# A change to a kernel

A Trainium2 kernel in Tile. Each change is traced through the code before it is run; then its result is given, and at the end why.

## The inputs

From the reference program:

~~~python
D_MODEL = 1024
BATCH = 1
SEQ = 512
DEPTH = 2
DEC_BATCH = 8
DEC_SEQ = 8
PAST_LEN = 2048
PAGE_SIZE = 128
HEAD_DIM = 64
NSA_HEADS = 4
NSA_KV_HEADS = 2
NSA_GROUP = NSA_HEADS // NSA_KV_HEADS
NSA_BLOCK = 64
NSA_TOPK = 16
NSA_WINDOW = 512
Q_BLOCK = 128
NUM_BUCKETS = 32
MAX_DISTANCE = 128
CONV_CH = D_MODEL // 4
CONV_WIDTH = 31
RET_HEADS = 4
RET_W = RET_HEADS * HEAD_DIM
RET_CHUNK = 64
ROPE_BASE = 10000.0
GDN_HEADS = 4
GDN_W = GDN_HEADS * HEAD_DIM
GDN_CONV = 4
GDN_CHUNK = 64
D_FF = 2816
FFN_CONV = 3
N_BRANCH = 4
BRANCH_W = NSA_HEADS * HEAD_DIM
EPS = 1e-6
NEG_INF = -1e30
IN_SPLITS = (NSA_HEADS * HEAD_DIM, 6 * NSA_KV_HEADS * HEAD_DIM, 3 * NSA_HEADS, 2 * CONV_CH, 4 * RET_W, 4 * GDN_W + 2 * GDN_HEADS, N_BRANCH * D_MODEL)
IN_COLS = sum(IN_SPLITS)
kernel_name = "hybrid_nsa_conv_retention_gdn_step"
_first_inputs = setup_inputs
_narrow_inputs = setup_inputs
~~~

The reference program's inputs, by name, type and shape:

~~~text
x_prompt: float32 [1, 512, 1024]
x_sample: float32 [8, 8, 1024]
cache_nsa_kv: float32 [160, 2, 128, 4, 2, 64]
cache_nsa_win: float32 [2, 8, 512, 2, 2, 64]
state_conv: float32 [2, 8, 30, 256]
state_ret: float32 [2, 8, 4, 64, 64]
state_gdn_conv: float32 [2, 8, 3, 768]
state_gdn: float32 [2, 8, 4, 64, 64]
state_ffn_conv: float32 [2, 8, 2, 2816]
page_table: int32 [8, 16]
c_prompt: float32 [1, 1024]
c_sample: float32 [8, 1024]
w_ada: float32 [2, 1024, 6144]
b_ada: float32 [2, 6144]
norms: float32 [2, 4, 1024]
w_in: float32 [2, 1024, 7700]
cmp_pool: float32 [2, 2, 64]
cmp_pe: float32 [2, 2, 64, 64]
rel_bias: float32 [32, 4]
conv_dw: float32 [2, 31, 256]
conv_dw_b: float32 [2, 256]
conv_ln_g: float32 [2, 256]
conv_ln_b: float32 [2, 256]
ret_gn: float32 [2, 256]
gdn_conv_w: float32 [2, 4, 768]
gdn_A_log: float32 [2, 4]
gdn_dt_bias: float32 [2, 4]
gdn_norm: float32 [2, 64]
w_branch: float32 [2, 4, 256, 1024]
w_out: float32 [2, 1024, 1024]
ffn_up: float32 [2, 1024, 5632]
ffn_dw: float32 [2, 3, 2816]
ffn_down: float32 [2, 2816, 1024]
~~~

## The kernel

This version passes the check below. Parts that the changes do not touch are left out, as marked.

~~~python
import math
from contextlib import ExitStack, contextmanager, nullcontext
import ml_dtypes
import numpy as np
import concourse.bass as bass
import concourse.tile as tile
from concourse import mybir
from concourse.tile_scheduler_rust import get_on_chip_tiles_written_by_instruction as written_tiles
F32 = mybir.dt.float32
F32R = mybir.dt.float32r
I32 = mybir.dt.int32
AF = mybir.ActivationFunctionType
OP = mybir.AluOpType
AX = mybir.AxisListType
PSUM = bass.MemoryType.PSUM
P = 128
D = 1024
KT = D // P
SEQ = 512
DB, DS = 8, 8
SMP = DB * DS
TOK = SEQ + SMP
HALF = TOK // 2
HS = [slice(0, HALF), slice(HALF, TOK)]
DEPTH = 2
HD = 64
PAST = 2048
PAGE = 128
NPAGE = PAST // PAGE
WIN = 512
DFF = 2816
FT = DFF // P
CW = 31
NEG = -1e30
EPS = 1e-6
NBUCK = 32
NOUT_ADA = 6 * D // P
NMID = 8
RATE = 0.32
LAG = 1
ADA = [[1, 0] * 16, [1, 0] * 16]
GADA = [8, 0]
GPLAN = [[0] * 2 + [1] * 20 + [2] * 2, [0] * 4 + [1] * 16]
FCH = [(0, 7), (7, 14), (14, 22)]
def _t5_bucket(dist):
    n = np.maximum(dist, 0)
    exact = NBUCK // 2
    v = np.log(np.maximum(n, 1).astype(np.float32) / np.float32(exact)) / np.float32(math.log(128 / exact)) * np.float32(NBUCK - exact)
    large = exact + v.astype(np.float32).astype(np.int32)
    return np.where(n < exact, n, np.minimum(large, NBUCK - 1))
# ... lines 51 to 78 left out
M_UCV, M_RQ, M_RK, M_RG, M_NQ, M_KS, M_KW, M_GQ, M_GZ, M_MG = 0, 4, 6, 8, 10, 12, 13, 14, 20, 22
NTR = 54
TMW = 788
T_KC, T_VC, T_VS, T_VW, T_RV, T_NGT, T_GA, T_GB = 0, 128, 256, 384, 512, 768, 780, 784
def _heads(a):
    t = np.zeros((DEPTH, P, 5, 4), np.float32)
    t[:, :, :4] = a[:, None, None]
    t[:, :64, 4, :2] = a[:, None, :2]
    t[:, 64:, 4, :2] = a[:, None, 2:]
    return t.reshape(DEPTH, P, 20)
def _lay(inp):
# ... lines 90 to 110 left out
    par = [
# ... lines 112 to 117 left out
        np.tile(f["gdn_norm"], (1, 2))[:, :, None],
# ... lines 119 to 138 left out
    o["pe"] = c(np.tile(f["cmp_pe"], (1, 1, 1, 2)).reshape(DEPTH, P, P))
# ... lines 140 to 149 left out
PB_ADA, PB_NORM, PB_DWB, PB_LNG, PB_LNB, PB_DW, PB_GN, PB_GW, PB_GDN, PB_FW, PB_AL, PB_DT = np.cumsum(
    [0, 48, 32, 2, 2, 2, 62, 2, 24, 1, 66, 20])
NPAR = 281
class Kern:
    def __init__(self, ctx, tc, ap, depth=DEPTH, dbg=None, mixers=True):
        self.ctx, self.tc, self.nc, self.ap = ctx, tc, tc.nc, ap
        self.depth, self.dbg, self.mixers = depth, dbg, mixers
        pool = lambda name, bufs, **k: ctx.enter_context(tc.tile_pool(name=name, bufs=bufs, **k))
        self.cp = pool("cp", 1)
        self.sp = pool("sp", 2)
        self.wp = pool("wp", 2)
        self.bp = pool("bp", 1)
# ... lines 162 to 169 left out
    def const(self, name, shape=None):
        a = self.ap[name]
        t = self.cp.tile(list(a.shape), F32, name=name)
        self.nc.sync.dma_start(t, a)
        return t
    @contextmanager
    def phase(self, name, psum=False):
        prev = self.cur, self.cps
        with ExitStack() as st:
            self.cur = st.enter_context(self.tc.tile_pool(name=name, bufs=1, reuse_waits="tile"))
            if psum:
                self.cps = st.enter_context(self.tc.tile_pool(name=name + "_ps", bufs=1, space=PSUM, reuse_waits="tile"))
            yield
        self.cur, self.cps = prev
    def ps(self, tag, bufs=1):
        return self.cps.tile([P, 512], F32, tag=tag, name=tag, bufs=bufs)
    def pt(self, name, shape=(TOK,), dt=F32, bufs=1, tag=None):
        return self.cur.tile([P] + list(shape), dt, tag=tag or name, name=name, bufs=bufs)
    def acc_tile(self, name):
        return [self.xp.tile([P, HALF], F32, tag="acc", name=name, bufs=3)]
    def hv(self, name):
        return self.sp.tile([P, HALF], F32, tag="hv", name=name, bufs=6)
    def order_allocs(self):
        info = mybir.DependencyInfo(mybir.DependencyClass.NoSync, mybir.DependencyReason.SCHED_ONLY)
        seen, last = set(), {}
        for i in self.nc.cur_bb.bb.instructions:
            for t in written_tiles(i):
                if t.name in seen:
                    continue
                seen.add(t.name)
                p = last.get(t.tag)
                if p is not None and p != i.name:
                    self.tc.add_manual_dep(i, p, info, reason="slots in program order")
                last[t.tag] = i.name
    def order_after(self):
        if self.first:
            info = mybir.DependencyInfo(mybir.DependencyClass.NoSync, mybir.DependencyReason.SCHED_ONLY)
            self.tc.add_manual_dep(self.nc.cur_bb.bb.instructions[-1], self.first, info, reason="program order")
        self.first = None
    @contextmanager
    def after_pe(self):
        info = mybir.DependencyInfo(mybir.DependencyClass.NoSync, mybir.DependencyReason.SCHED_ONLY)
        ins = self.nc.cur_bb.bb.instructions
        n = len(ins)
        mark = next(i.name for i in reversed(ins) if isinstance(i, mybir.InstMatmult))
        yield
        for i in self.nc.cur_bb.bb.instructions[n:]:
            if isinstance(i, mybir.InstMatmult):
                self.tc.add_manual_dep(i, mark, info, reason="program order")
    @contextmanager
    def in_one_go(self):
        info = mybir.DependencyInfo(mybir.DependencyClass.NoSync, mybir.DependencyReason.SCHED_ONLY)
        ins = self.nc.cur_bb.bb.instructions
        n = len(ins)
        yield
        first, *rest = [i for i in self.nc.cur_bb.bb.instructions[n:] if isinstance(i, mybir.InstMatmult)]
        for i in rest:
            self.tc.add_manual_dep(i, first.name, info, reason="in one go")
    def copy_late(self, n):
        for dst, src in self.late[:n]:
            self.first = self.nc.cur_bb.bb.instructions[-1].name
            self.nc.sync.dma_start(dst, src)
            self.order_after()
        del self.late[:n]
    def turn(self, out, src, ident, p=0):
        if p:
            self.nc.tensor.matmul(out, src, ident, start=True, stop=True)
        else:
            self.nc.tensor.transpose(out, src, ident)
    def ax(self, name="ax"):
        return self.pa.tile([P, 512], F32, tag="ax", name=name)
    def load_w(self, src, n=KT):
        return self.split_w(src, n, P)
    def split_w(self, src, n, cols, hi=None, lo=None):
        nc = self.nc
        view = lambda t: t[:, :n * cols].rearrange("p (k n) -> p k n", n=cols)
        raw = view(self.raw_tile())
        if hi is None:
            hi, lo = (view(self.wp.tile([P, 1104], F32R, tag=x, name=x, bufs=3)) for x in ("whi", "wlo"))
        with self.tc.high_priority():
            nc.sync.dma_start(raw, src)
            self.order_after()
            nc.scalar.activation(hi, raw, AF.Copy)
            nc.vector.tensor_sub(lo, raw, hi.bitcast(F32))
        return hi, lo
    def fil_tile(self):
        return self.fp.tile([P, 2048], F32, tag="fil", name="fil", bufs=self.fb)
    def filler(self, n=1):
        for _ in range(n):
            if len(self.begun) > 1 or not self.fillers:
                self.filler_end()
            if self.fillers:
                self.begun.append(self.fillers.pop(0)())
    def ada_slot(self, n=None):
        for _ in range(self.ada_plan.pop(0) if self.ada_plan else 0):
            if len(self.ada_begun) > 1 or not self.adas:
                self.ada_end()
            if self.adas:
                self.ada_begun.append(self.adas.pop(0)())
    def ada_end(self):
        if self.ada_begun:
            self.ada_begun.pop(0)()
    def filler_slot(self):
        if self.plan:
            self.filler(self.plan.pop(0))
    def filler_end(self):
        if self.begun:
            self.begun.pop(0)()
    def raw_tile(self):
        return self.wp.tile([P, 1104], F32, tag="raw", name="raw", bufs=2)
    def mm(self, w, acts, half, k0=0, n=None):
# ... lines 281 to 283 left out
        ps = self.pm.tile([P, HALF], F32, tag="mm", name="mm")
# ... lines 285 to 292 left out
    def split(self, src, hi, lo, eng=None):
        nc = self.nc
        nc.scalar.activation(hi, src, AF.Copy)
        (eng or nc.vector).tensor_sub(lo, src, hi.bitcast(F32))
    def ada_init(self):
        nc = self.nc
        c = self.pt("cT", (KT, 32))
        nc.sync.dma_start(c, self.ap["cT"])
        t = self.cp.tile([P, KT, 32], F32, name="csl")
        nc.scalar.activation(t, c, AF.Tanh, scale=0.5)
        nc.vector.scalar_tensor_tensor(t, t, 1.0, c, op0=OP.add, op1=OP.mult)
        nc.vector.tensor_scalar(t, t, 0.5, None, op0=OP.mult)
        self.csil = t
    def ada_piece(self, l, q, k, box, mod, par):
        nc = self.nc
        if self.fbig is None:
            t, aday = self.fil_tile(), self.fp.tile([P, 512], F32, tag="aday", name="aday")
# ... lines 310 to 331 left out
    def mod_scale(self, dst, norm, scale, one):
        self.nc.vector.scalar_tensor_tensor(dst, scale, float(one), norm.unsqueeze(2).to_broadcast([P, KT, 9]),
                                            op0=OP.add, op1=OP.mult)
    def inv_rms(self, srcs, nh, scale, sel, get):
# ... lines 336 to 345 left out
        if len(srcs) == KT:
            info = mybir.DependencyInfo(mybir.DependencyClass.NoSync, mybir.DependencyReason.SCHED_ONLY)
            for i in nc.cur_bb.bb.instructions[k0:]:
                if isinstance(i, mybir.InstMatmult):
                    self.tc.add_manual_dep(i, self.squared, info, reason="program order")
        r = self.sp.tile([P, HALF // 2], F32, tag="thin", name="thin", bufs=1)[:, :w]
# ... lines 352 to 357 left out
    def sq_acc(self, acc, src, k, eng=None):
        nc = self.nc
        if k == 0:
            nc.scalar.activation(acc[0], src, AF.Square)
            return
        s = self.xp.tile([P, HALF], F32, tag="sq", name="sq", bufs=2)
        nc.scalar.activation(s, src, AF.Square)
        if k == KT - 1:
            acc.append(s)
        else:
            (eng or nc.gpsimd).tensor_add(acc[0], acc[0], s)
    @staticmethod
    def bc(m):
        return m[:, :, 1:9].unsqueeze(3).to_broadcast([P, KT, DB, DS])
    def norm_mod(self, half, r, A, B, h):
# ... lines 373 to 375 left out
        if n < HALF:
            u = self.xp.tile([P, KT, SMP], F32, tag="nts", name="nts")
# ... lines 378 to 398 left out
    def sample_cols(self, r, n):
        if n == HALF:
            return None
        t = self.sm("rs")
        self.nc.scalar.activation(t, r[:, n:], AF.Copy)
        return t
    def sm(self, name):
        return self.xp.tile([P, SMP], F32, tag="sm", name=name, bufs=2)
    def resid(self, half, y, r, G, acc):
# ... lines 408 to 410 left out
        if n < HALF:
            u = self.xp.tile([P, KT, SMP], F32, tag="nts", name="rts")
# ... lines 413 to 433 left out
    def row_norm(self, acc, half):
        return self.inv_rms(acc, 1, 1.0 / D, self.sel1, lambda: self.ps("nr", 2))[0]
# ... lines 436 to 446 left out
            def half(ft, j, w, hf):
                p = self.mm(w, h, hf)
                if j:
                    nc.scalar.activation(val[ft][:, HS[hf]], p, AF.Copy)
                elif hf == 0:
                    nc.scalar.activation(gb[ft][:, 2:2 + HALF], p, AF.Copy)
                else:
                    nc.scalar.activation(gb[ft][:, 2 + HALF:2 + SEQ], p[:, :SEQ - HALF], AF.Copy)
                    nc.vector.tensor_copy(gs[ft][:, :, 2:10], p[:, SEQ - HALF:].rearrange("p (b t) -> p b t", b=DB))
# ... lines 456 to 519 left out
    def evac(self, dst, ps, scale=1.0):
        self.nc.scalar.activation(dst, ps, AF.Copy, scale=scale)
    def proj(self, l, m, h, name, scale=1.0, bufs=1):
        w = self.load_w(self.ap["wtr"][l, m])
        t = self.pt(name, bufs=bufs)
        for hf in range(2):
            ps = self.mm(w, h, hf)
            with self.tc.high_priority():
                self.evac(t[:, HS[hf]], ps, scale)
        return t
    def proj_tm(self, l, c0, n, h, dst, extra=None):
# ... lines 531 to 534 left out
        for tt in range(5):
            np_ = P if tt < 4 else SMP
            s = slice(tt * P, tt * P + np_)
            ps = self.pm.tile([P, HALF], F32, tag="mm", name="mmt")
# ... lines 539 to 547 left out
    def gsplit(self, src, n, i):
        hi, lo = (self.mp.tile([P, TOK], F32R, tag="bo", name=x, bufs=8) for x in ("bh", "bl"))
        nc = self.nc
        nc.scalar.activation(hi, src, AF.Copy, scale=0.5)
        nc.vector.scalar_tensor_tensor(lo, src, 0.5, hi.bitcast(F32), op0=OP.mult, op1=OP.subtract)
        if self.dbg and f"d_o{n}" in self.dbg:
            nc.sync.dma_start(self.ap[f"d_o{n}"][:, i], src)
        return hi, lo
    def colsum(self, mat, srcs, hf):
        ps = self.ps("a", 4)
        for i, t in enumerate(srcs):
            self.nc.tensor.matmul(ps[:, :HALF], mat, t[:, HS[hf]], start=i == 0, stop=i == len(srcs) - 1)
        return ps[:, :HALF]
    def silu2(self, z, name, bufs=1):
        t = self.pt(name, bufs=bufs)
        self.nc.scalar.activation(t, z, AF.Tanh, scale=0.5)
        self.nc.vector.scalar_tensor_tensor(t, t, 1.0, z, op0=OP.add, op1=OP.mult)
        return t
# ... lines 566 to 651 left out
    def ctile(self, name):
        a = self.ap[name]
        t = self.pt(name, (a.shape[1],))[:a.shape[0]]
        self.nc.sync.dma_start(t, a)
        return t
    def ctile3(self, name):
        a = self.ap[name]
        t = self.pt(name, a.shape[1:])
        self.nc.sync.dma_start(t, a)
        return t
    def retention(self, l, par, h, rv, qraw, kraw, tick):
# ... lines 663 to 683 left out
        with self.phase("rchunk", True):
            S = [self.pt(f"rS{p}", (HD,)) for p in range(2)]
# ... lines 686 to 743 left out
                    def update(p, S0, add):
                        nc.vector.scalar_tensor_tensor(S0, S0, self.gam[:, 2 + p:3 + p], add, op0=OP.mult, op1=OP.add)
# ... lines 746 to 753 left out
    def hx(hd):
        return 2 * (hd % 2) + hd // 2
    def load_state(self, l, src, tags=("S0", "S1")):
        S0 = []
        for p in range(2):
            t = self.pt("S0", (DB, HD), bufs=1 if tags[0] == "S0" else 2, tag=tags[p])
            self.nc.sync.dma_start(t, self.ap[src][l, p])
            S0.append(t)
        return S0
    def on_state(self, out, x, S0, s):
        for e, p in ((0, 0), (1, 1), (0, 1), (1, 0)):
            b, c = 64 * e, 64 * p
            self.nc.tensor.matmul(out[e][c:c + 64, :], x[p][b:b + 64, s], S0[p][b:b + 64].rearrange("p b e -> p (b e)"),
                                  start=True, stop=True)
    def own_state(self, dst, out, mask, add):
        nc = self.nc
        for e in range(2):
            o = out[e].rearrange("p (b d) -> p b d", b=DB)
            nc.vector.tensor_mul(o, o, mask[e].unsqueeze(2).to_broadcast([P, DB, HD]))
            d = dst[:, e * HD:(e + 1) * HD]
            nc.vector.tensor_reduce(d, out[e].rearrange("p (b d) -> p d b", b=DB), axis=AX.X, op=OP.add)
        nc.vector.tensor_add(dst, dst, add)
    def sample_state(self, l, S0, dst, o, att, v, kz, q, mask, update, ps, tags=("vx0", "vx1", "oT")):
# ... lines 777 to 787 left out
        pt = ps[3]()
# ... lines 789 to 791 left out
        vx = []
# ... lines 793 to 804 left out
    def gdn(self, l, par, h, tok, feed):
# ... lines 806 to 837 left out
        ps = self.ax("gcs")
# ... lines 839 to 847 left out
        kdec, be = small("kdec"), small("be")
# ... lines 849 to 897 left out
        with self.phase("gchunk", True):
            lmt = self.pt("lm", (7 * 32,), mybir.dt.bfloat16)
            nc.sync.dma_start(lmt, self.ap["lm"])
            S = [self.pt(f"gS{p}", (HD,)) for p in range(2)]
            HDJ = [0, 2, 1, 3]
            hv = lambda t: t.rearrange("p (h t) -> p h t", h=4)
            state = {}
            def inverse(tt, lane):
# ... lines 906 to 915 left out
                GB = pp()
# ... lines 917 to 955 left out
                def mm32(out, lhsT, rhs, r, c):
                    nc.tensor.matmul(out, lhsT, rhs, start=True, stop=True, tile_position=(32 * r, 32 * c))
                U, X, W, WT = f4("U"), f32("X"), f32("Wc"), f4("W")
# ... lines 959 to 975 left out
                for lv in range(1, nl):
                    end = lv == nl - 1
                    R = f32("R")
# ... lines 979 to 997 left out
                if pr:
# ... lines 999 to 1019 left out
                    R = self.pt("R64", (4, 64))
# ... lines 1021 to 1131 left out
                def update(p, t, add):
                    nc.gpsimd.tensor_mul(t, t, glb[:, p * 8:p * 8 + 8].unsqueeze(2).to_broadcast([P, DB, HD]))
                    nc.vector.tensor_add(t, t, add)
# ... lines 1135 to 1137 left out
            def both(*gs):
                nonlocal due
                for _ in self.turns(*gs):
                    due += RATE
                    while due >= 1:
                        next(feed, None)
                        due -= 1
# ... lines 1145 to 1156 left out
    def bias_tabs(self):
        rb = self.pt("rb", (4,))[:NBUCK]
        self.nc.sync.dma_start(rb, self.ap["rb"])
        return rb, self.ctile("nbA"), self.ctile("nbB")
    def bias_init(self, rb, ta, tb):
        nc = self.nc
        oh, o31, selh, J, msk = ta[:, :384], ta[:, 384:512], ta[:, 512:], tb[:, :P], tb[:, P:]
        ps = self.ps("s", 2)
# ... lines 1165 to 1167 left out
        bd = self.dp.tile([4, 384], F32, name="bias_dram")
        nc.gpsimd.dma_start(bd, w)
        ps = self.ps("s", 2)
# ... lines 1171 to 1182 left out
        ps = self.ps("s", 2)
# ... lines 1184 to 1186 left out
        self.bias = self.dp.tile([P, 1160], F32, name="near_bias")
        nc.gpsimd.dma_start(self.bias, bias)
    def softmax(self, S, negmax, ssum):
        nc = self.nc
        nc.vector.tensor_reduce(negmax, S, AX.X, OP.max, negate=True)
        nc.scalar.activation(S, S, AF.Exp, bias=negmax, accum_out=ssum)
    def nsa(self, l, par, h, tok, cmp, mid, more):
# ... lines 1194 to 1197 left out
        kvc, pool, pl64, pe = cmp
        o = [self.mp.tile([P, TOK], F32, tag="no", name="no", bufs=2) for _ in range(2)]
# ... lines 1200 to 1203 left out
        kn = [self.pt(f"kn{i}", (SMP,)) for i in range(2)]
        vx = self.pt("nvx", (256,))
        bias = self.pt("nb", (1160,))
        nc.sync.dma_start(bias, self.bias)
        nb, nbs = bias[:, :1024].rearrange("p (h n) -> p h n", h=4), bias[:, 1024:]
        S = [self.pt(f"S{G}", (PAST + SMP,)) for G in range(2)]
        self.pgp = self.cur
        with self.phase("nprompt", True):
            def proj(m, smp, scale=1.0):
                w = self.load_w(ap["wtr"][l, m])
                t = self.pt("praw", (SEQ,), bufs=2, tag="E")
                for hf in range(2):
                    ps = self.mm(w, h, hf)
                    n = min(SEQ - HS[hf].start, HALF)
                    with self.tc.high_priority():
                        self.evac(t[:, HS[hf].start:HS[hf].start + n], ps[:, :n], scale)
                        if n < HALF:
                            self.evac(smp, ps[:, n:], scale)
                return t
            q, qs = [], [self.pt(f"qs{g}", (SMP,)) for g in range(2)]
            for g in range(2):
                t = proj(M_NQ + g, qs[g], HD ** -0.5)
                q.append([])
                for c in range(2):
                    hi, lo = (self.pt(f"nqh{c}", (256,), F32R) if not g and x == "h" else
                              self.sp.tile([P, HALF], F32R, tag="hv", name="nq" + x, bufs=6)[:, :256] for x in "hl")
# ... lines 1230 to 1269 left out
    def turns(*gs):
        gs = list(gs)
        while gs:
            for x in list(gs):
                if next(x, gs) is gs:
                    gs.remove(x)
            yield
    def both(self, *gs):
        for _ in self.turns(*gs):
            pass
    def page_init(self):
        nc = self.nc
        n = DB * NPAGE
        self.ix4 = self.cp.tile([P, DEPTH, DB, NPAGE // 4], I32, name="ix4")
        self.ix2 = self.cp.tile([P, DEPTH, DB, NPAGE // 2], I32, name="ix2")
# ... lines 1285 to 1299 left out
    def page_tile(self):
        return self.pgp.tile([P, 512], F32, tag="pg", name="pg", bufs=8)
    def pages(self, dst, src, ix, l, b, j):
        self.nc.gpsimd.indirect_dma_start(out=dst, out_offset=None, in_=self.ap[src],
                                          in_offset=bass.IndirectOffsetOnAxis(ap=ix[:, l, b, j:j + 1], axis=0))
    def cmp_init(self, l):
        nc, ap = self.nc, self.ap
        c = self.bp.tile([P, 156], F32, tag="cpool", name="cpool")
        pool = c[:, :124].rearrange("p (c n) -> p c n", c=2)
        pl64 = c[:, 124:]
        pe = self.bp.tile([P, P], F32, tag="cpe", name="cpe")
# ... lines 1311 to 1313 left out
        kvc = [self.bp.tile([P, 4, P], F32, tag="kvc", name="kvc", bufs=2) for _ in range(2)]
        ps = self.ax("cpe")
# ... lines 1316 to 1318 left out
        for G in range(2):
# ... lines 1320 to 1324 left out
    def cmp_unit(self, l, cmp, G, qd, bp):
        t = self.fil_tile()
        pg = t.rearrange("p (b j n) -> p b j n", b=2, j=4)
        for i in range(2):
            self.pages(t[:, 1024 * i:1024 * i + 1024], "cc", self.ix4, l, 4 * G + 2 * bp + i, qd)
        return lambda: self.cmp_end(cmp, G, qd, bp, pg)
    def cmp_end(self, cmp, G, qd, bp, pg):
        nc = self.nc
        kvc, p4 = cmp[0][G], self.p4
        ps = self.pm.tile([P, HALF], F32, tag="mm", name="cmps")
# ... lines 1335 to 1344 left out
        ps = self.pm.tile([P, HALF], F32, tag="mm", name="cmps")
        for c in range(2):
            for b4 in range(4):
                nc.tensor.matmul(ps[32 * b4:32 * b4 + 32, c * P:(c + 1) * P], self.selkv[:, c], kvc[:, b4], start=True, stop=True,
                                 tile_position=(0, 32 * b4))
        nc.vector.tensor_copy(kvc[:, :2], ps[:, :2 * P].rearrange("p (c n) -> p c n", c=2))
    def nsa_prompt(self, l, q, kT, kva, kvb, gt, nb, pool, pl64, pe, o):
        nc = self.nc
        ps = self.ps("t")
# ... lines 1354 to 1357 left out
        nc.vector.tensor_copy(pc, ps[:, 8:9])
        kw = self.pt("kcw", (P,), tag="Sc")[:, :96]
        nc.gpsimd.memset(kw, 0.0)
        kc = kw[:, 32:64]
        for b in (0, 64):
            nc.vector.tensor_scalar(kc[b:b + 64, b // 8:b // 8 + 8], ps[b:b + 64, :8], pc[b:b + 64], None, op0=OP.add)
        ps = self.ps("t")
        for hd in range(4):
            oo = ps[32 * hd:32 * hd + 32, :P]
            nc.tensor.matmul(oo, pl64[64:], pe[64:], start=True, stop=False, tile_position=(64, 32 * hd))
            for tt in range(4):
                nc.tensor.matmul(oo, pool[:, 1, 30 - 2 * tt:62 - 2 * tt], kva[tt][:, P:], start=False, stop=tt == 3,
                                 tile_position=(0, 32 * hd))
        vc = self.pt("vc", (P,))
        nc.vector.tensor_copy(vc, ps[:, :P])
# ... lines 1373 to 1381 left out
        ps = self.ps("t")
        kch, kcl = self.pt("kch", (96,), F32R), self.pt("kcl", (96,), F32R)
        self.split(kw, kch, kcl)
        for c in range(2):
            for g in range(2):
                for x, ws in zip(q[g][c], ((kch, kcl), (kch,))):
                    for w in ws:
                        nc.tensor.matmul(ps[:64, 256 * c:256 * c + 256], w[:, 32 - 32 * g:96 - 32 * g], x,
                                         start=g == c == 0 and x is q[0][0][0] and w is kch, stop=g == c == 1 and x is q[1][1][1])
        ST = self.pt("ST", (SEQ,), bufs=2, tag="E")[:64]
        self.evac(ST, ps[:64])
        ps = self.ps("t")
# ... lines 1394 to 1411 left out
        ps = self.ps("t")
# ... lines 1413 to 1417 left out
        for i in range(4):
# ... lines 1419 to 1421 left out
            for g in range(2):
                po = self.ps("o")
                qh, ql = (t[:, i % 2 * P:i % 2 * P + P] for t in q[g][i // 2])
                for kv, r in enumerate(rows):
                    hd = 2 * kv + g
                    nc.tensor.matmul(po[r, :P], vc[32 * hd:32 * hd + 32, r], PcT[32 * hd:32 * hd + 32, s],
                                     start=True, stop=False, tile_position=(32 * hd, 64 * kv))
                for br in range(2):
                    kh, kl = kT[br]
                    S2 = self.cps.tile([P, 2, 512], F32, tag="s2", name="s2", bufs=1)
                    S = [S2[:, kv, :nk] for kv in range(2)]
                    with self.in_one_go():
                        for j, (w, x) in enumerate(((qh, kh), (qh, kl), (ql, kh))):
                            for kv in (1, 0):
                                nc.tensor.matmul(S[kv], w[rows[kv]], x[rows[kv], :nk], start=j == 0, stop=j == 2)
                    E = []
                    for kv in range(2):
# ... lines 1439 to 1446 left out
                        nc.vector.tensor_scalar(e[:, :nk], e[:, :nk], ss, gc, op0=OP.mult, op1=OP.mult)
                        E.append(e)
                    ET = []
                    for kv in range(2):
# ... lines 1451 to 1454 left out
                        self.evac(et[:, :nk], pt[:, :nk])
                        ET.append(et)
                    with self.in_one_go():
                        for j in range(i + 1):
                            for kv in (1, 0):
                                nc.tensor.matmul(po[rows[kv], :P], kvb[j][:, P * br + 64 * kv:P * br + 64 * kv + 64],
                                                 ET[kv][:, j * P:(j + 1) * P], start=False, stop=br == 1 and j == i)
                self.evac(o[g][:, s], po[:, :P])
                yield
    def sample_scores(self, l, qd, Ss):
        nc = self.nc
        for G, i in ((0, 0), (0, 1), (0, 2), (0, 3), (1, 0), (1, 1), (1, 2), (1, 3)):
            big = []
            for b4 in range(4):
                pg = self.page_tile().rearrange("p (i a n) -> p i a n", i=2, a=2)
                for t in range(2):
                    self.pages(pg[:, t].rearrange("p a n -> p (a n)"), "ck", self.ix2, l, 4 * G + b4, 2 * i + t)
                big.append(pg)
            yield
            sc = [self.ps("t"), self.ax("sc1")]
            with self.after_pe():
                for kv in range(2):
                    for b4 in range(4):
                        for e in range(2):
                            nc.tensor.matmul(sc[e][32 * b4:32 * b4 + 32, :2 * P],
                                             qd[64 * e:64 * e + 64, kv, 4 * G + b4].rearrange("p a g t -> p (a g t)"),
                                             big[b4][64 * e:64 * e + 64, :, kv], start=kv == 0, stop=kv == 1,
                                             tile_position=(64 * e, 32 * b4))
            for e in range(2):
                self.evac(Ss[G][:, :PAST].rearrange("p (t e n) -> p t e n", e=2, n=P)[:, 2 * i:2 * i + 2, e],
                          sc[e][:, :2 * P].rearrange("p (t n) -> p t n", n=P))
    def nsa_sample(self, l, qb, qd, kn, vx, nbs, gt, kvc, Ss, o, more):
        nc, ap = self.nc, self.ap
        MB, Gm, MB8, WM8, hm, kvm, selO, selT = (self.ctile(x) for x in ("MB", "Gm", "MB8", "WM8", "hmask", "kvm", "selO", "selT"))
        lowc = self.ctile3("low")
        nbn2 = self.pt("nbn", (2 * DB, 8))
        nc.vector.tensor_add(nbn2, MB8.rearrange("p (b j) -> p b j", j=8), nbs[:, P:].unsqueeze(1).to_broadcast([P, 2 * DB, 8]))
        cb = self.pt("cb", (4, 32))
        nc.vector.tensor_copy(cb, MB.rearrange("p (b n) -> p b n", b=4))
        nc.vector.tensor_add(cb[:, :, 30:32], cb[:, :, 30:32], nbs[:, 63:128:64].unsqueeze(1).to_broadcast([P, 4, 2]))
        qs = lambda b: qb[:, b].rearrange("p a g t -> p (a g t)")
        qg = lambda G: qb[:, 4 * G:4 * G + 4].rearrange("p b a g t -> p (b a g t)")
        kept = {}
        def chain(G):
            S, Sw = Ss[G], self.pt("Sw", (TOK,))
            pss = lambda: self.ps("s", 2)
            nbn = nbn2[:, G * DB:(G + 1) * DB]
            kcs = kvc[G][:, 0]
            ps = pss()
            nc.tensor.transpose(ps[:, :P], kcs, self.ident)
            kcT = self.pt("kcT", (P,))
            self.evac(kcT, ps[:, :P])
            ps = pss()
            nc.tensor.matmul(ps[:, :P], qg(G), kcT, start=True, stop=True)
            C = self.pt("C", (4, 32), bufs=2)
            nc.vector.tensor_add(C, ps[:, :P].rearrange("p (b n) -> p b n", b=4), cb)
            st = self.pt("st", (12,), bufs=2)
            Cf = C.rearrange("p b n -> p (b n)")
            self.softmax(Cf, st[:, 0:1], st[:, 1:2])
            nc.vector.reciprocal(st[:, 1:2], st[:, 1:2])
            nc.vector.tensor_scalar(Cf, Cf, st[:, 1:2], None, op0=OP.mult)
            p32 = self.pt("p32", (32,))
            nc.vector.tensor_reduce(p32, C.rearrange("p b n -> p n b"), AX.X, OP.add)
            yield
            sw = pss()
            for b4 in range(4):
                kw = self.page_tile()
                nc.sync.dma_start(kw, ap["kwin"][l, 4 * G + b4])
                nc.tensor.matmul(sw[32 * b4:32 * b4 + 32, :], qs(4 * G + b4), kw, start=True, stop=True, tile_position=(0, 32 * b4))
            self.evac(Sw[:, :WIN], sw)
            nc.vector.tensor_add(Sw[:, :8], Sw[:, :8], WM8)
            nc.vector.tensor_add(Sw[:, WIN - P:WIN], Sw[:, WIN - P:WIN], nbs[:, :P])
            ps = pss()
            nc.tensor.matmul(ps[:, :SMP], qg(G), kn[1], start=True, stop=True)
            nc.vector.tensor_add(Sw[:, WIN:], ps[:, :SMP], nbn.rearrange("p b j -> p (b j)"))
            self.softmax(Sw, st[:, 4:5], st[:, 5:6])
            yield
            ps = pss()
            nc.tensor.matmul(ps[:, :32], Gm, p32, start=True, stop=True)
            sco = self.pt("sco", (30,))
# ... lines 1535 to 1546 left out
            yield
            ps = pss()
            nc.tensor.matmul(ps[:, :12], selT[:, G * P:(G + 1) * P], gt[:SMP, 4], start=True, stop=True)
            gr = self.pt("gr", (12,))
            nc.vector.tensor_mul(gr, ps[:, :12], hm)
            nc.vector.tensor_reduce(st[:, 8:11], gr.rearrange("p (r h) -> p r h", r=3), AX.X, OP.add)
            ps = pss()
            nc.tensor.matmul(ps[:, :SMP], qg(G), kn[0], start=True, stop=True)
            nc.vector.tensor_add(S[:, PAST:], ps[:, :SMP], nbn.rearrange("p b j -> p (b j)"))
            nc.vector.tensor_add(S[:, PAST - P:PAST], S[:, PAST - P:PAST], nbs[:, :P])
            S3 = S[:, :PAST].rearrange("p (n j) -> p n j", j=64)
            nc.vector.tensor_add(S3, S3, rank.unsqueeze(2).to_broadcast([P, 32, 64]))
            self.softmax(S, st[:, 2:3], st[:, 3:4])
            nc.vector.reciprocal(st[:, 3:4], st[:, 3:4])
            nc.vector.reciprocal(st[:, 5:6], st[:, 5:6])
            nc.vector.tensor_mul(st[:, 9:11], st[:, 9:11], st[:, 3:6:2])
            yield
            kept[G] = Cf, Sw, st
        def values(G):
            S, (Cf, Sw, st) = Ss[G], kept[G]
            acc = self.ps("o")
            oa = [acc[:, i * P:(i + 1) * P] for i in range(3)]
            ps = self.ps("t")
            nc.tensor.transpose(ps[:, :P], Cf, self.ident)
            nc.tensor.transpose(ps[:SMP, P:2 * P], S[:, PAST:], self.ident)
            nc.tensor.transpose(ps[:SMP, 2 * P:3 * P], Sw[:, WIN:], self.ident)
            cT = self.pt("cT3", (3, P))
            nc.gpsimd.memset(cT[SMP:, 1:], 0.0)
            self.evac(cT[:, 0], ps[:, :P])
            self.evac(cT[:SMP, 1:], ps[:SMP, P:3 * P].rearrange("p (a n) -> p a n", a=2))
            nc.tensor.matmul(oa[0], cT[:, 0], kvc[G][:, 1], start=True, stop=True)
            nc.tensor.matmul(oa[2], cT[:, 2], vx[:, P:], start=True, stop=False)
            yield
            def load(qi):
                vps = []
                for b4 in range(4):
                    b = 4 * G + b4
                    vp = self.page_tile().rearrange("p (a n) -> p a n", a=4)
                    if qi < 4:
                        self.pages(vp.rearrange("p a n -> p (a n)"), "cv", self.ix4, l, b, qi)
                    else:
                        nc.sync.dma_start(vp, ap["vwin"][l, b].rearrange("(p a) n -> p a n", a=4))
                    vps.append(vp)
                return vps
            order = (4, 0, 1, 2, 3)
            vps = [load(q) for q in order[:G + 1]]
            for i, qi in enumerate(order):
                src = S[:, qi * 512:(qi + 1) * 512] if qi < 4 else Sw[:, :WIN]
                ps = self.ps("t")
                for t in range(4):
                    nc.tensor.transpose(ps[:, t * P:(t + 1) * P], src[:, t::4], self.ident)
                pT = self.pt("pT", (4, P), bufs=2)
                self.evac(pT, ps.rearrange("p (a n) -> p a n", a=4))
                yield
                vp = vps.pop(0)
                with self.after_pe():
                    if i == 1:
                        nc.tensor.matmul(oa[1], cT[:, 1], vx[:, :P], start=True, stop=False)
                    for t in range(4):
                        for b4 in range(4):
                            nc.tensor.matmul(oa[1 if i else 2][32 * b4:32 * b4 + 32], pT[:, t, 32 * b4:32 * b4 + 32], vp[b4][:, t],
                                             start=False, stop=i in (0, 4) and t == 3, tile_position=(0, 32 * b4))
                if i + G + 1 < 5:
                    vps.append(load(order[i + G + 1]))
            os_ = self.pt("os", (P,))
            nc.vector.tensor_scalar(os_, oa[0], st[:, 8:9], None, op0=OP.mult)
            for j in (1, 2):
                nc.vector.scalar_tensor_tensor(os_, oa[j], st[:, 8 + j:9 + j], os_, op0=OP.mult, op1=OP.add)
            nc.vector.tensor_mul(os_, os_, kvm)
            ps = self.ps("s", 2)
            for g in range(2):
                nc.tensor.matmul(ps[:, g * 32:g * 32 + 32], os_, selO[:, g * 32:g * 32 + 32], start=True, stop=True)
                self.evac(o[g][:, SEQ + 32 * G:SEQ + 32 * G + 32], ps[:, g * 32:g * 32 + 32])
            yield
        self.both(chain(0), more)
        self.both(values(0), chain(1), more)
        self.both(values(1), more)
        for _ in more:
            pass
        self.late = [(ap["o_kws"][l, :, :, :WIN - DS], ap["kwin"][l, :, :, DS:]),
                     (ap["o_vws"][l, :, :WIN - DS, :], ap["vwin"][l, :, DS:, :])]
        nc.sync.dma_start(ap["o_kws"][l, :, :, WIN - DS:].rearrange("b p t -> p b t"),
                          kn[1].rearrange("p (b t) -> p b t", b=DB))
        for b in range(DB):
            nc.sync.dma_start(ap["o_vws"][l, b, WIN - DS:, :], vx[DS * b:DS * b + DS, P:])
    def gates(self, l, n, m, h, gts, pace=nullcontext):
        w = self.load_w(self.ap["wtr"][l, M_MG + 8 * n + m])
        for hf in range(2):
            with pace():
                ps = self.mm(w, h, hf)
            self.nc.scalar.activation(gts[hf], ps, AF.Tanh, scale=0.5)
            yield
    def merge_parts(self, l, n, br, h, f, first, m0=0, m1=8, ahead=(), pace=nullcontext):
        nc = self.nc
        for m in range(m0, m1):
            if m < len(ahead):
                gts = ahead[m]
            else:
                gts = [self.mp.tile([P, HALF], F32, tag="gate", name="gate", bufs=3) for _ in range(2)]
# ... lines 1646 to 1648 left out
            for hf in range(2):
# ... lines 1650 to 1654 left out
                else:
                    nc.vector.scalar_tensor_tensor(gm, gm, 1.0, ps, op0=OP.add, op1=OP.mult)
                    nc.gpsimd.tensor_add(fm, fm, gm)
    def merge(self, *args, **kw):
        for _ in self.merge_parts(*args, **kw):
            self.filler_slot()
    def mixing(self, l, par, h, f, cmp):
        nc = self.nc
        tok = self.mp.tile([P, 5, 20], F32, tag="tok", name="tok")
        with self.phase("conv"):
            ys = [self.pt("cvy", bufs=2) for _ in range(2)]
            with self.phase("ret"):
                rv = []
                def put_c(tt, n, o):
# ... lines 1669 to 1675 left out
                    if tt == 4:
# ... lines 1677 to 1680 left out
                        nc.gpsimd.tensor_copy(tok[SMP:, tt, 18:20], tok[SMP:, tt, 16:18])
                    rv.append(t)
                qraw, kraw = ([self.pt(x, bufs=2) for _ in range(2)] for x in ("rqw", "rkw"))
                self.ada_plan = list(ADA[l])
# ... lines 1685 to 1687 left out
                def tick():
                    self.ada_slot()
                    next(taps, None)
# ... lines 1691 to 1698 left out
        with self.phase("gdn"):
# ... lines 1700 to 1703 left out
            def feed():
                self.fbig = None
                self.fillers += self.adas[:GADA[l]]
                del self.adas[:GADA[l]]
                self.plan = list(GPLAN[l])
                for parts in (self.merge_parts(l, 2, ret, h, f, True), self.merge_parts(l, 1, conv, h, f, False, 0, 4)):
                    for _ in parts:
                        self.filler_slot()
                        yield
                while self.begun:
                    self.filler_end()
                self.fbig = fbig
            gdn = self.gdn(l, par, h, tok, feed())
        ahead = []
        def mid():
            self.merge(l, 1, conv, h, f, False, 4)
            self.merge(l, 3, gdn, h, f, False, 0, NMID)
        def more():
            yield from self.merge_parts(l, 3, gdn, h, f, False, NMID, pace=self.after_pe)
            for m in range(4):
                g = self.mp.tile([P, TOK], F32, tag="bo", name="ga", bufs=8)
                ahead.append([g[:, s] for s in HS])
                yield from self.gates(l, 0, m, h, ahead[m], self.after_pe)
        with self.phase("nsa"):
            o = self.nsa(l, par, h, tok, cmp, mid, more())
        nsa = []
        for g in range(2):
            hi, lo = (self.mp.tile([P, TOK], F32R, tag="bo", name=x, bufs=8) for x in ("bh", "bl"))
            self.split(o[g], hi, lo)
            if self.dbg and "d_o0" in self.dbg:
                nc.sync.dma_start(self.ap["d_o0"][:, g], o[g])
            nsa.append((hi, lo))
        self.merge(l, 0, nsa, h, f, False, ahead=ahead)
    def out_proj(self, l, h, f, after):
        nc = self.nc
# ... lines 1739 to 1744 left out
        with self.phase("wout"):
            ws = []
            for hf in range(2):
                acc = self.acc_tile("macc")
                for m in range(8):
                    if hf == 0:
                        ws.append([self.pt(f"w{x}{m}", (KT, P), F32R) for x in "hl"])
                        self.split_w(self.ap["wout"][l, m], KT, P, *ws[m])
                    fm = f[m][:, HS[hf]]
                    self.evac(fm, self.mm(ws[m], h, hf))
                    self.sq_acc(acc, fm, m)
                    if hf and m == LAG:
                        after(0, acc0)
                acc0 = acc
            after(1, acc)
    def x_tiles(self):
        self.xp = self.cur
        self.x3 = self.pt("x", (KT, TOK))
        self.x = [self.x3[:, k] for k in range(KT)]
    def load_x(self, src):
        self.sel1 = self.pt("sel1", (512,))
        self.nc.sync.dma_start(self.sel1, self.ap["sel1"])
        for k in range(KT):
            self.nc.sync.dma_start(self.x[k], src[:, k])
    def layer_init(self, l):
        par = self.sp.tile([P, NPAR], F32, tag="par", name="par")
        self.nc.sync.dma_start(par, self.ap["par"][l])
        mod = self.sp.tile([P, 48, 9], F32, tag="mod", name="mod")
        mul = self.sp.tile([P, 4, KT, 9], F32, tag="mul", name="mul")
        def ada(q, kp, box):
            end = self.ada_piece(l, q, kp, box, mod, par)
            def fin():
                end()
                for i, last, src, one in ((0, 0, 8, 1), (1, 1, 16, 0), (2, 2, 32, 1), (3, 2, 40, 0)):
                    if q == last and kp == KT - 1:
                        self.mod_scale(mul[:, i], par[:, PB_NORM + 8 * i:PB_NORM + 8 * i + 8], mod[:, src:src + 8], one)
            return fin
# ... lines 1782 to 1785 left out
    def layer_cmp(self, l):
        cmp = self.cmp_init(l)
        units = [lambda G=G, qd=qd, bp=bp: self.cmp_unit(l, cmp, G, qd, bp) for G in range(2) for qd in range(4) for bp in range(2)]
        self.fillers += units
        return cmp
    def run(self):
        nc, ap = self.nc, self.ap
        self.eps = self.cp.tile([P, 1], F32, name="eps")
        nc.vector.memset(self.eps, EPS)
        self.ones = self.cp.tile([P, P], F32, name="ones")
        nc.vector.memset(self.ones, 1.0)
        self.h3 = [self.cp.tile([P, KT, TOK], F32R, name=x) for x in ("hh", "hl")]
        h = [tuple(t[:, k] for t in self.h3) for k in range(KT)]
        self.fbig = None
        fbig = self.cp.tile([P, KT * TOK], F32, name="f")
        f = [fbig[:, k * TOK:(k + 1) * TOK] for k in range(KT)]
        self.f3 = fbig.rearrange("p (k t) -> p k t", k=KT)
        xd = self.dp.tile([P, KT, TOK], F32, name="xd")
        def norm1(hf, acc=None):
            _, mod, mul = cur
            self.norm_mod(hf, self.row_norm(acc, hf) if acc is not None else None, mul[:, 0], mod[:, 0:8], h)
        with self.phase("x0", True):
            self.fp, self.fb = self.cur, 5
            self.x_tiles()
            with self.phase("bias"):
# ... lines 1811 to 1826 left out
                self.selkv = self.cp.tile([P, 2, 32], F32, name="selkv")
# ... lines 1828 to 1857 left out
                def norm2(hf, acc):
                    self.norm_mod(hf, self.row_norm(acc, hf), A2, mod[:, 24:32], h)
                def mixed(hf, acc):
                    a = self.acc_tile("accx")
                    a = self.resid(hf, f, self.row_norm(acc, hf), G1, a)
                    norm2(hf, a)
                def done(hf, acc):
                    a = None if last else self.acc_tile("accy")
                    a = self.resid(hf, f, self.row_norm(acc, hf), G2, a)
                    for k in range(0, KT, 4):
                        nc.sync.dma_start((ap["o_y"] if last else xd)[:, k:k + 4, HS[hf]], self.x3[:, k:k + 4, HS[hf]])
                    if not last:
                        nonlocal cur
                        cur = nxt
                        norm1(hf, a)
# ... lines 1873 to 1882 left out
def _constants():
# ... lines 1884 to 1889 left out
    pos = np.concatenate([np.arange(SEQ), PAST + np.tile(np.arange(DS), DB)]).astype(f4)
    inv = (f4(10000.0) ** (-np.arange(half, dtype=f4) / f4(half))).astype(f4)
    ang = (pos[None, :] * inv[:, None]).astype(f4).astype(np.float64)
    o["cos"] = np.tile(np.cos(ang), (4, 1)).astype(f4)
    o["sin"] = np.tile(np.concatenate([-np.sin(ang), np.sin(ang)], 0), (2, 1)).astype(f4)
# ... lines 1895 to 1901 left out
    loc = np.concatenate([np.arange(SEQ) % P, np.tile(np.arange(DS), DB)])
# ... lines 1903 to 1909 left out
    same = (i[:64, None] // 8) == (i[None, :64] // 8)
# ... lines 1911 to 1927 left out
    o["gmB"] = np.tile(gmB, (2, 1))
    lm = [((t >> (v + 1)) == (u >> (v + 1))) & (((t >> v) & 1) == 1) & (((u >> v) & 1) == 0) for v in range(7)]
    lm = [np.tile(m[:32, :32], (4, 1)) for m in lm[:5] + [t == u, lm[0].T]]
# ... lines 1931 to 1933 left out
    oh31 = np.tile((np.arange(NBUCK) == NBUCK - 1)[:, None], (1, P))
# ... lines 1935 to 1944 left out
    o["hmask"] = np.tile(rh[:, None] == np.arange(4)[None], (1, 3)).astype(f4)
# ... lines 1946 to 1954 left out
_OUTS = {
# ... lines 1956 to 1979 left out
    wins = np.stack([r["o_kws"].transpose(0, 1, 3, 2), r["o_vws"]], 3)
    st = lambda a: a.reshape(DEPTH, 1, 4, HD, HD)
# ... lines 1982 to 1999 left out
def kernel(**inputs):
# ... lines 2001 to 2005 left out
    ap = {n: nc.dram_tensor(n, a.shape, mybir.dt.from_np(a.dtype), kind="ExternalInput").ap() for n, a in arrays.items()}
    for n, shape in _OUTS.items():
        ap[n] = nc.dram_tensor(n, shape, F32, kind="ExternalOutput").ap()
# ... lines 2009 to 2013 left out
~~~

## The check

Each version is built for the chip and then run in the instruction-level simulator with its race detector on. The run must end, and the outputs must be finite and agree with the reference within bounds. A version can fail by a data race, a semaphore race, a deadlock, NaN or inf, wrong values, a read of memory that it has not written, or a refusal by the build. The simulator fills memory that was never written with NaN and refuses most reads of bytes that still belong to an earlier tile. Tile gives a tile its slot at its first write; tiles of one tag take their slots in the order in which the code first writes them, while other ready work may be reordered; a deadlock over slots is found when the kernel is built.

## Change 1, to the kernel above

~~~diff
--- before.py
+++ after.py
@@ -1575,22 +1575,9 @@
             self.evac(cT[:, 0], ps[:, :P])
             self.evac(cT[:SMP, 1:], ps[:SMP, P:3 * P].rearrange("p (a n) -> p a n", a=2))
             nc.tensor.matmul(oa[0], cT[:, 0], kvc[G][:, 1], start=True, stop=True)
-            nc.tensor.matmul(oa[2], cT[:, 2], vx[:, P:], start=True, stop=False)
             yield
-            def load(qi):
-                vps = []
-                for b4 in range(4):
-                    b = 4 * G + b4
-                    vp = self.page_tile().rearrange("p (a n) -> p a n", a=4)
-                    if qi < 4:
-                        self.pages(vp.rearrange("p a n -> p (a n)"), "cv", self.ix4, l, b, qi)
-                    else:
-                        nc.sync.dma_start(vp, ap["vwin"][l, b].rearrange("(p a) n -> p a n", a=4))
-                    vps.append(vp)
-                return vps
-            order = (4, 0, 1, 2, 3)
-            vps = [load(q) for q in order[:G + 1]]
-            for i, qi in enumerate(order):
+            for i in range(5):
+                qi = i
                 src = S[:, qi * 512:(qi + 1) * 512] if qi < 4 else Sw[:, :WIN]
                 ps = self.ps("t")
                 for t in range(4):
@@ -1598,16 +1585,18 @@
                 pT = self.pt("pT", (4, P), bufs=2)
                 self.evac(pT, ps.rearrange("p (a n) -> p a n", a=4))
                 yield
-                vp = vps.pop(0)
+                if not lots:
+                    load()
+                vp = lots.pop(0)
                 with self.after_pe():
-                    if i == 1:
-                        nc.tensor.matmul(oa[1], cT[:, 1], vx[:, :P], start=True, stop=False)
+                    if i in (0, 4):
+                        r = 1 + i // 4
+                        nc.tensor.matmul(oa[r], cT[:, r], vx[:, (r - 1) * P:r * P], start=True, stop=False)
                     for t in range(4):
                         for b4 in range(4):
-                            nc.tensor.matmul(oa[1 if i else 2][32 * b4:32 * b4 + 32], pT[:, t, 32 * b4:32 * b4 + 32], vp[b4][:, t],
-                                             start=False, stop=i in (0, 4) and t == 3, tile_position=(0, 32 * b4))
-                if i + G + 1 < 5:
-                    vps.append(load(order[i + G + 1]))
+                            nc.tensor.matmul(oa[1 + i // 4][32 * b4:32 * b4 + 32], pT[:, t, 32 * b4:32 * b4 + 32], vp[b4][:, t],
+                                             start=False, stop=i > 2 and t == 3, tile_position=(0, 32 * b4))
+                load()
             os_ = self.pt("os", (P,))
             nc.vector.tensor_scalar(os_, oa[0], st[:, 8:9], None, op0=OP.mult)
             for j in (1, 2):
@@ -1618,7 +1607,22 @@
                 nc.tensor.matmul(ps[:, g * 32:g * 32 + 32], os_, selO[:, g * 32:g * 32 + 32], start=True, stop=True)
                 self.evac(o[g][:, SEQ + 32 * G:SEQ + 32 * G + 32], ps[:, g * 32:g * 32 + 32])
             yield
+        todo, lots = [(G, qi) for G in range(2) for qi in range(5)], []
+        def load():
+            if not todo:
+                return
+            G, qi = todo.pop(0)
+            lots.append([])
+            for b in range(4 * G, 4 * G + 4):
+                vp = self.page_tile().rearrange("p (a n) -> p a n", a=4)
+                if qi < 4:
+                    self.pages(vp.rearrange("p a n -> p (a n)"), "cv", self.ix4, l, b, qi)
+                else:
+                    nc.sync.dma_start(vp, ap["vwin"][l, b].rearrange("(p a) n -> p a n", a=4))
+                lots[-1].append(vp)
+        load()
         self.both(chain(0), more)
+        load()
         self.both(values(0), chain(1), more)
         self.both(values(1), more)
         for _ in more:
~~~

### Trace

1. The hunks in order.
 - `values`, first hunk: drops the early `oa[2]` opening matmul on `vx[:, P:]`, drops the local `load(qi)` and the preload `vps = [load(q) for q in order[:G + 1]]`, and replaces the order (4, 0, 1, 2, 3) by 0 to 4. Touches the tag "pg" (8 buffers) and the "o" PSUM tile.
 - `values`, second hunk: takes a lot from the shared list `lots`, opens `oa[1]` at i = 0 and `oa[2]` at i = 4, moves the stop flags, calls `load()` after each lot.
 - Third hunk: adds `todo`, `lots` and `load()` shared by both G; one `load()` before `chain(0)`, one before `both(values(0), chain(1), more)`.

2. Names. `load` and `lots` are assigned in `nsa_sample` after the body of `values` but before any call of `values(0)`, so the closures resolve. Inside `load`, `G, qi = todo.pop(0)` is local to it. `todo` begins as (0,0), (0,1), ..., (0,4), (1,0), ..., (1,4): ten lots. Each `values` consumes five, in the order 0 to 4, and `lots` is first in, first out. So values(0) at i = 0 gets (0,0), at i = 4 gets (0,4), the `vwin` lot; values(1) at i = 0 gets (1,0). `src` uses `Sw[:, :WIN]` for qi = 4, matching. No mispairing.

3. Accumulation in the "o" bank. `oa[0]`, `oa[1]`, `oa[2]` are columns 0 to 127, 128 to 255 and 256 to 383 of one 2 KiB bank. New order: `oa[0]` opens and closes; at i = 0, r = 1 opens `oa[1]` with `vx[:, 0:128]`; the lots i = 0 to 3 add to `oa[1 + i // 4]` = `oa[1]`, with stop at i = 3, t = 3. At i = 4, r = 2 opens `oa[2]` with `vx[:, 128:256]` and `cT[:, 2]`, and the window lot adds to it.
 Does the start at i = 4 clear bits that `oa[1]` still needs? The Trainium skill's PSUM page says that a `first_mm` clears the bits of the whole bank over the quadrants written, not the data. `oa[1]` has had its last addition at i = 3, so its data stays and nothing more is added. The sums are those intended, provided the matmuls keep that order. No fault in flags.

4. `cT` and `vx`. `cT[:SMP, 1:]` and the memset of `cT[SMP:, 1:]` are still emitted before the first yield, so rows 0 to 127 of `cT[:, 1]` and `cT[:, 2]` are written before i = 0. `vx` is the same operand in both versions, only its halves are read at other moments.

5. Slots of "pg": `page_tile` has `bufs=8`, and a lot takes 4 tiles. Count from the new `load()` calls.
 - `load()` before `chain(0)`: lot L0 = (0,0), 4 slots. It is read only in values(0) at i = 0.
 - chain(0), second turn: four `kw = self.page_tile()`, 4 slots. 8 in use. They are read by the `sw` matmuls in the same turn and then released.
 - `load()` after `both(chain(0), more)`: L1 = (0,1), 4 slots, the ones the `kw` tiles freed. Now L0 and L1 fill all 8.
 None of this stalls so far.

6. The turns of `both(values(0), chain(1), more)`. `turns` runs until every generator is exhausted, so `more` was drained by `both(chain(0), more)`; here it yields nothing further.
 - Round 1: values(0) runs to its first yield (the `oa[0]` matmul). chain(1) runs to the yield after `p32`.
 - Round 2: values(0) does the four transposes of i = 0, the evac to `pT`, and yields at the `yield` before `lots.pop(0)`. chain(1) runs its second turn: `kw = self.page_tile()` and `nc.sync.dma_start(kw, ap["kwin"][l, 4 * G + b4])` four times, each followed by its `sw` matmul, then `nc.tensor.matmul(ps[:, :SMP], qg(G), kn[1], ...)`.
 - Round 3: values(0) pops L0 and issues the matmuls that read it, under `after_pe`.
 So chain(1)'s first `kw` asks for a ninth "pg" tile while L0 and L1 hold 8.

7. Can the L0 matmuls be scheduled ahead of chain(1)'s `kw`, although they are written later? Slots are given by the scheduler and other ready work may be reordered, so this has to be settled by the edges. `after_pe` takes `mark = next(i.name for i in reversed(ins) if isinstance(i, mybir.InstMatmult))` when it is entered and adds an edge from each matmul of the block to that mark. On entry in round 3 the last matmul emitted is chain(1)'s `kn[1]` matmul of round 2; `more` adds none between. So every matmul on L0, the `oa[1]` opener included, must follow that `kn[1]` matmul.

8. Does the `kn[1]` matmul in turn wait for `kw`? Its output is `ps = pss()`, a fresh tile of tag "s", and the preceding tile of that tag is `sw = pss()`. `order_allocs` ties the first write of each tile to the first write of the previous tile with its tag: `p = last.get(t.tag)`, then `add_manual_dep(i, p, ...)`. The `kn[1]` matmul is the first write of its "s" tile; the first write of `sw` is the b4 = 0 matmul, which reads `kw` number 0. The stated first-write order per tag gives the same edge. So `kn[1]` follows the first `sw` matmul, which needs the DMA of `kw` 0, which needs a "pg" slot.

9. Who can free that slot? L0's four tiles are released after their readers, which are only the i = 0 matmuls of round 3. L1's readers are the i = 1 matmuls, later still and needing their own `after_pe` mark. `sample_scores` tiles, even if some were alive earlier, would only make the count tighter. Could `kw` be given a slot before L1? L1 is written ahead of `kw` in code, and tiles of one tag take their first writes in that order, so no. The cycle is closed: `kw` 0 waits for a release of L0; L0 waits for its matmuls; those wait for `kn[1]`; `kn[1]` waits for the `sw` matmul; that waits for `kw` 0.

10. Comparison with the removed lines, to test the count: there values(0) preloaded `order[:G + 1]`, one lot for G = 0, so when chain(1) asked for four `kw` the holding was 4 + 4 = 8. The two-lot preload applied only for G = 1, when no chain follows. The new pair of `load()` calls makes it 8 + 4 before any lot is consumed. The figure agrees with the passing code.

11. Remaining places. In values(1) the lots would come in as slots free, with no chain beside them; nothing further is met. Operand legality: `vx[:, (r - 1) * P:r * P]` and the tile positions are as before.

12. Weighing. The flags, indices and lot order hold up. The slot cycle in steps 6 to 9 does not depend on timing: it is forced by tag order and by `after_pe` on every schedule, and appears while the build allocates slots, before anything runs. Some helper bodies (kernel, run) are left out, but the rule on tag order stands on its own. Forecast: a deadlock over the "pg" slots in chain(1).

Verdict before the run: it deadlocks (chance of passing: 4 in 100).

### Result

The version deadlocked.

~~~text
DeadlockException: Deadlock detected!
Tile cT3_9008 (needed by I-9009, InstMemset from kernel.py::1574) is waiting for a slot of tag 'cT3' (without tag= or offset=, a tile's tag is its name) of pool 'nsample' (bufs=1); all of that tag's slots are held by cT3_8733.
Tile pg_8762 (needed by I-8763, InstDMACopy from kernel.py::1522) is waiting for a slot of tag 'pg' (without tag= or offset=, a tile's tag is its name) of pool 'nsa' (bufs=8); all of that tag's slots are held by pg_8394, pg_8398, pg_8402, pg_8406, pg_8712, pg_8716, pg_8720, pg_8724.
Tile kvc_10410 (needed by I-10417, InstMemset from kernel.py::1320) is waiting for a slot of tag 'kvc' (without tag= or offset=, a tile's tag is its name) of pool 'bp' (bufs=2); all of that tag's slots are held by kvc_10409, kvc_420.
Tile t_8914 (needed by I-8915, InstMatmult from kernel.py::1584) is waiting for a slot of tag 't' (without tag= or offset=, a tile's tag is its name) of pool 'nsample_ps' (bufs=1); all of that tag's slots are held by t_8868.
Tile pT_8873 (needed by I-8874, InstActivation from kernel.py::521) is waiting for a slot of tag 'pT' (without tag= or offset=, a tile's tag is its name) of pool 'nsample' (bufs=2); all of that tag's slots are held by pT_8759, pT_8820.
Tile raw_9520 (needed by I-9523, InstDMACopy from kernel.py::250) is waiting for a slot of tag 'raw' (without tag= or offset=, a tile's tag is its name) of pool 'wp' (bufs=2); all of that tag's slots are held by raw_9364, raw_9442.
Tile whi_9365 (needed by I-9368, InstActivation from kernel.py::252) is waiting for a slot of tag 'whi' (without tag= or offset=, a tile's tag is its name) of pool 'wp' (bufs=3); all of that tag's slots are held by whi_9201, whi_9281, whi_9339.
If the tiles on a line above must be live at the same time, raise bufs= for their tag or give some of them another tag.
  line 2013, in kernel: with tile.TileContext(nc) as tc, ExitStack() as ctx:
~~~

## Trying a fix

Steps 6 to 9 found this fault. `pg_8762`, at line 1522, is the first `kw` of `chain(1)`; lot (0,0), `pg_8394` to `pg_8406`, and lot (0,1), `pg_8712` to `pg_8724`, fill `bufs=8`. The second lot must be loaded after those `kw` reads, keeping the shared lead of two.

~~~diff
--- before.py
+++ after.py
@@ -1522,4 +1522,6 @@
                 nc.sync.dma_start(kw, ap["kwin"][l, 4 * G + b4])
                 nc.tensor.matmul(sw[32 * b4:32 * b4 + 32, :], qs(4 * G + b4), kw, start=True, stop=True, tile_position=(0, 32 * b4))
+            if G:
+                load()
             self.evac(Sw[:, :WIN], sw)
             nc.vector.tensor_add(Sw[:, :8], Sw[:, :8], WM8)
@@ -1623,5 +1625,4 @@
         load()
         self.both(chain(0), more)
-        load()
         self.both(values(0), chain(1), more)
         self.both(values(1), more)
~~~

At the `kw` tiles of `chain(1)` only lot (0,0) is live, so 4 + 4 fit in 8. Lot (0,1) then takes the slots of the `kw` tiles, whose matmuls are already written, and each later lot follows a consumed one. The lists stay first in, first out. The remaining risk is a fault hidden so far, such as the new order of the three sums in the "o" bank; their starts still come one after another. Chance of passing: 88 in 100.

The patched version deadlocked.

~~~text
DeadlockException: Deadlock detected!
Tile cT3_9008 (needed by I-9009, InstMemset from kernel.py::1576) is waiting for a slot of tag 'cT3' (without tag= or offset=, a tile's tag is its name) of pool 'nsample' (bufs=1); all of that tag's slots are held by cT3_8717.
Tile Sw_8722 (needed by I-8774, InstActivation from kernel.py::521) is waiting for a slot of tag 'Sw' (without tag= or offset=, a tile's tag is its name) of pool 'nsample' (bufs=1); all of that tag's slots are held by Sw_8410.
Tile s_8822 (needed by I-8823, InstMatmult from kernel.py::1535) is waiting for a slot of tag 's' (without tag= or offset=, a tile's tag is its name) of pool 'nsample_ps' (bufs=2); all of that tag's slots are held by s_8745, s_8777.
[cut]
~~~

### A second try, on top of the first

The shown part of the message, which is cut, no longer names "pg"; another fault that the first one hid now shows. `Sw_8722`, the `Sw` of `chain(1)`, waits for `Sw_8410` of `chain(0)`, and `bufs=1`. The line `qi = i` moved the window lot from first to last, so `values(0)` still transposes the old `Sw` at i = 4, while `chain(1)` writes the new one in round 2. That write empties `sw`; the two "s" slots, `s_8745` and `s_8777`, stay held, and `s_8822` for the `Gm` matmul waits. The lots after it are tied by `after_pe` behind that matmul, so i = 4 is never reached. A repair must read `Sw` before `chain(1)` writes it, or add a buffer. Window first, with matching flags and list, costs no space and keeps the shared lookahead.

~~~diff
--- before.py
+++ after.py
@@ -1579,6 +1579,5 @@
             nc.tensor.matmul(oa[0], cT[:, 0], kvc[G][:, 1], start=True, stop=True)
             yield
-            for i in range(5):
-                qi = i
+            for i, qi in enumerate((4, 0, 1, 2, 3)):
                 src = S[:, qi * 512:(qi + 1) * 512] if qi < 4 else Sw[:, :WIN]
                 ps = self.ps("t")
@@ -1592,11 +1591,11 @@
                 vp = lots.pop(0)
                 with self.after_pe():
-                    if i in (0, 4):
-                        r = 1 + i // 4
+                    if i < 2:
+                        r = 2 - i
                         nc.tensor.matmul(oa[r], cT[:, r], vx[:, (r - 1) * P:r * P], start=True, stop=False)
                     for t in range(4):
                         for b4 in range(4):
-                            nc.tensor.matmul(oa[1 + i // 4][32 * b4:32 * b4 + 32], pT[:, t, 32 * b4:32 * b4 + 32], vp[b4][:, t],
-                                             start=False, stop=i > 2 and t == 3, tile_position=(0, 32 * b4))
+                            nc.tensor.matmul(oa[1 if i else 2][32 * b4:32 * b4 + 32], pT[:, t, 32 * b4:32 * b4 + 32], vp[b4][:, t],
+                                             start=False, stop=i in (0, 4) and t == 3, tile_position=(0, 32 * b4))
                 load()
             os_ = self.pt("os", (P,))
@@ -1610,5 +1609,5 @@
                 self.evac(o[g][:, SEQ + 32 * G:SEQ + 32 * G + 32], ps[:, g * 32:g * 32 + 32])
             yield
-        todo, lots = [(G, qi) for G in range(2) for qi in range(5)], []
+        todo, lots = [(G, qi) for G in range(2) for qi in (4, 0, 1, 2, 3)], []
         def load():
             if not todo:
~~~

In round 2 `values(0)` emits its last transposes of `Sw` before `chain(1)` writes its own, so one buffer suffices. The list and the loop share one order, `oa[2]` is complete at i = 0 before `oa[1]` opens at i = 1, and at most two lots, or one lot and four `kw` tiles, need the 8 "pg" slots. The cut part of the message may hide a further cycle, but no other single-buffer tile of `chain` outlives its turn into `values`. Chance of passing: 92 in 100.

The patched version passed the check.

The pass confirms that reading the window lot first lets one `Sw` buffer serve; the patched version was not run on a chip. With the shared `load()` moved into `chain(1)`, it cures both faults for the check. It gives up the order 0 to 4 and the second lot ahead while `chain(1)` takes its `kw` tiles. `bufs=2` for `Sw` might keep that order. The second patch was not tried without the first. The try's claim about the other tiles of `chain` also rests on lines that are left out, such as 1535 to 1546.

## Why change 1 failed

Two rules decide the case. Tiles of one tag take their slots in the order in which the code first writes them, as the check states. A slot comes free only after its tile's last reader, and `after_pe` in the code ties each matmul of its block, here the readers of the lots, behind one earlier matmul, its mark. So a reader written after a waiting tile's turn may itself wait for that tile.

For "pg" the starting kernel was protected by its count: `values(0)` had preloaded one lot beside the four `kw` tiles, 4 + 4 = 8.

For `Sw` it was protected by its order, (4, 0, 1, 2, 3). `values(0)` ran before `chain(1)` in each round, so its transposes of `Sw` were all written before `chain(1)` wrote its own. With the window last, the transposes of i = 4 need the single "t" slot after i = 3, whose evac needs the "pT" slot of i = 1, and that slot is read by matmuls tied behind the `Gm` matmul. The change took away both protections, and the full "pg" slots stopped the build before `Sw` was reached.

On a chip. The build stops while the instructions are being ordered, so no program exists and nothing reaches a chip.

The trace in hindsight. The forecast of a deadlock over "pg" was right. Steps 7 and 8 decided it: the `after_pe` mark is the `kn[1]` matmul, which the order of tag "s" ties behind the `sw` matmul.

The trace missed the second fault. Step 12 says that the "lot order" holds up, and step 11 that "nothing further is met"; step 2 checked only how lots pair with `src`. With the window lot last, `Sw` of `chain(0)` is still needed when `chain(1)` writes its own into the single buffer.

Step 11, "In values(1) the lots would come in as slots free", is also wrong for two of the five lots: (1,0) and (1,1) are loaded at i = 3 and i = 4 of `values(0)`, since two lots come before it and five `load()` calls inside it. The first message settles step 9's doubt about `sample_scores`: the eight holders are the two lots, with no other page tile.

To carry over. When a preload is moved earlier, count the slots its tag holds at every other place that takes tiles of that tag, and follow manual edges such as `after_pe` to see whether the holders' readers were placed behind the waiting write. When a loop's order changes, do the same for each tile whose read moves later and whose tag has no spare buffer for the next one.
